# A change to a kernel

A Trainium2 kernel in raw Bass. Each change is traced through the code before it is run; then its result is given, and at the end why.

## The inputs

From the reference program:

~~~python
D_MODEL = 1024
BATCH = 1
SEQ = 512
DEPTH = 1
PLE_DIM = 256
D_FF = 2816
MLA_HEADS = 8
MLA_NOPE = 64
MLA_ROPE = 32
MLA_QK = MLA_NOPE + MLA_ROPE
MLA_V = 64
MLA_Q_RANK = 256
MLA_KV_RANK = 128
ROPE_THETA = 10000.0
DIFF_HEADS = 4
DIFF_QK = 64
DIFF_V = 2 * DIFF_QK
MIX_WIDTH = MLA_HEADS * MLA_V + DIFF_HEADS * DIFF_V
IN_SIZES = (MLA_Q_RANK, MLA_KV_RANK, MLA_ROPE,
            DIFF_HEADS * 2 * DIFF_QK, DIFF_HEADS * 2 * DIFF_QK, DIFF_HEADS * DIFF_V)
N_IN = sum(IN_SIZES)
IN_OFFSETS = [int(v) for v in np.cumsum(IN_SIZES)[:-1]]
Q_BLOCK = 128
EPS = 1e-6
CHUNK = 64
N_META = 16
HEAD_DIM = 64
ROPE_DIM = HEAD_DIM // 4
ROPE_THETA_2 = 500000.0
SB_HEADS = 8
DSA_HEADS = 8
KV_LATENT = 128
NOPE_DIM = HEAD_DIM - ROPE_DIM
IDX_HEADS = 8
IDX_DIM = 64
TOPK_MAX = 256
N_GROUPS = 4
EXP_PER_GROUP = 8
N_EXPERTS = N_GROUPS * EXP_PER_GROUP
TOP_E = 2
D_EXPERT = 512
EXPERT_BLOCK = 128
NORM_EPS = 1e-6
SB_W = SB_HEADS * HEAD_DIM
DSA_W = DSA_HEADS * HEAD_DIM
def setup_inputs(seed=0):
    out = dict(first_inputs(seed))
    for name, value in second_inputs(seed + 1).items():
        if name != "x":
            out[name + "_2"] = value
    return out
def setup_inputs(seed=0):
    import zlib
    import numpy as np
    out = dict(_drawn_inputs(seed))
    spreads = {}
    factors = {'g_ffn1': 2.9,
     'g_q_lat': 8.0,
     'g_kv_lat': 4.904,
     'g_mla_q': 8.0,
     'g_mla_k': 7.337,
     'g_diff_q': 3.609,
     'g_diff_k': 3.032,
     'g_diff_sub': 3.057,
     'g_ffn2': 3.96,
     'g_ple_in': 6.951,
     'b_ple_gate': 6.067,
     'g_ple_out': 3.373,
     'norm_mix_g_2': 3.454,
     'b_group_2': 48.168,
     'b_router_2': 41.064,
     'norm_final_g_2': 8.1,
     'norm_ffn_g_2': 8.0}
    for name, (base, spread) in spreads.items():
        noise = np.random.default_rng([zlib.crc32(name.encode()), seed]).standard_normal(out[name].shape)
        drawn = base * np.exp(spread * noise) if base else spread * noise
        out[name] = __import__('jax').numpy.asarray(drawn.astype(out[name].dtype))
    for name, factor in factors.items():
        out[name] = (out[name] * factor).astype(out[name].dtype)
    return out
~~~

## The kernel

This version passes the check below. Parts that the changes do not touch are left out, as marked.

~~~python
from contextlib import ExitStack
import numpy as np
import concourse.bass as bass
from concourse import mybir
from concourse.bass import ds
F32 = mybir.dt.float32
I32 = mybir.dt.int32
U32 = mybir.dt.uint32
ALU = mybir.AluOpType
ACT = mybir.ActivationFunctionType
# ... lines 11 to 17 stand in the diff
S2 = S1 + META
FF = 2816
FT = FF // P
TOK_TILES = [(0, 128), (128, 128), (256, 128), (384, 128), (512, 16)]
# ... lines 22 to 25 left out
MLA_SCALE = 96 ** -0.5
HEAD_SCALE = 64 ** -0.5
# ... lines 28 to 37 left out
    def psum(self, PS, bank, lo=0, hi=P):
# ... lines 39 to 45 left out
    def matmul(self, nc, PS, bank, lhsT, rhs, start, stop, lo=0, m=P):
        for c in range(self.cuts):
            last = nc.tensor.matmul(PS[lo:lo + m, bank + c, 0:self.n], lhsT,
                                    rhs[:, c * self.n:(c + 1) * self.n], start=start, stop=stop)
        return last
G1 = Geometry(S1, 1)
G2 = Geometry(S2, 2)
class Seen:
    def __init__(self):
        self.n = 0
    def after(self, k=1):
        self.n += k
        return self.n
class Ring:
    def __init__(self):
        self.next, self.loads, self.uses = 0, [0, 0], [0, 0]
    def chunk(self, dmas=1):
        s = self.next
        self.next ^= 1
        self.loads[s] += 16 * dmas
        self.uses[s] += 1
        return s, self.loads[s], self.uses[s]
    def looped(self, i, k, dmas=1):
        s = self.next ^ k
        return s, i * (16 * dmas) + (self.loads[s] + 16 * dmas), i + (self.uses[s] + 1)
    def loop_over(self, count, dmas=1):
        for s in range(2):
            self.loads[s] += 16 * dmas * count
            self.uses[s] += count
SHAPE_CONSTS = (("ident", P), ("tri", P), ("before", P), ("strict", P), ("negdiag", P), ("bd64", P), ("bd32", P),
# ... lines 76 to 81 left out
def gain_columns(inputs):
# ... lines 83 to 87 left out
    for x in ("q", "k"):
        gain = np.asarray(inputs["g_mla_" + x])[0]
        got[f"mla_{x}_nope"], got[f"mla_{x}_rope"] = columns(gain[:64], 2), columns(gain[64:], 4)
    bias = np.concatenate([np.asarray(inputs["b_group_2"])[0], np.asarray(inputs["b_router_2"])[0]])
    got["router_bias"] = np.tile(bias[None], (P, 1))
    for n, _ in GAINS[-4:]:
# ... lines 94 to 119 left out
    c["c_cos1"] = np.tile(np.cos(ang).T, (4, 1)).astype(f)
    c["c_sin1"] = np.tile(np.sin(ang).T, (4, 1)).astype(f)
# ... lines 122 to 148 left out
def program(nc, I, out, dbg=None, stop=99):
    ctx = ExitStack()
    with ctx:
        HT0, XN0, WS0, CONST0 = 0, 4224, 8448, 14592
        WORK0, WORDS = 16512, 53200
        M = ctx.enter_context(nc.sbuf_tensor("M", [P, WORDS], F32))
        PS = ctx.enter_context(nc.psum_tensor("PS", [P, 8, 512], F32))
        def at(off, *shape, rows=(0, P), dt=None):
            size = int(np.prod(shape))
            assert off + size <= WORDS, (off, size)
            ap = M[rows[0]:rows[1], off:off + size]
            if dt is not None:
                ap = ap.bitcast(dt)
            if len(shape) == 2:
                return ap.rearrange("p (a b) -> p a b", b=shape[1])
            if len(shape) == 3:
                return ap.rearrange("p (a b c) -> p a b c", b=shape[1], c=shape[2])
            return ap
        hT = at(HT0, KD, S2)
        h1 = hT[:, :, META:S2]
        xnT = at(XN0, KD, S2)
        slots = [at(WS0 + 3072 * s, 3072) for s in range(2)]
        def slot(s, off, *shape):
            return at(WS0 + 3072 * s + off, *shape)
# ... lines 173 to 177 left out
        C = {n: const(w) for n, w in SHAPE_CONSTS}
# ... lines 179 to 182 left out
        ones, lam_tmp, neg_lam, eps_col = const(P), const(8), const(1), const(1)
        def sem(name):
            return ctx.enter_context(nc.semaphore(name))
        consts_in = sem("consts_in")
        ones_set = sem("ones_set")
        stage_done = sem("stage_done")
        w_ready = [sem(f"w_ready{s}") for s in range(2)]
        w_used = [sem(f"w_used{s}") for s in range(2)]
        out_done = sem("out_done")
        WORKERS = 4
        stage_no = {}
        def stage(eng, name):
            n = stage_no[name] = stage_no.get(name, 0) + 1
            eng.drain().then_inc(stage_done, 1)
            eng.wait_ge(stage_done, WORKERS * n)
# ... lines 198 to 205 left out
        def sems(*names):
            return [sem(n) for n in names]
# ... lines 208 to 214 left out
        credits = [(w_used[0], 1), (w_used[1], 1), (tp_free, 2), (ffh_ready, 2), (acc_free, 2)]
        rings = {e: Ring() for e in ("pe", "act", "dve", "pool", "sp")}
# ... lines 217 to 219 left out
        def after(e, s, k=1):
            count(e, s)
            return seen[e][id(s)].after(k)
# ... lines 223 to 225 left out
        LN = "natural_log"
        def norm_pe(pe, G):
            for a in range(KD):
                pe.wait_ge(sq_ready, after("pe", sq_ready))
                last = G.matmul(nc, PS, 6, ones, xnT[:, a, 0:G.T], a == 0, a == KD - 1)
            last.then_inc(ss_ready, 1)
        def norm_act(act, G, src):
            for a in range(KD):
                nc.scalar.activation(xnT[:, a, 0:G.T], src[:, a, :], ACT.Square).then_inc(sq_ready, 1)
            nc.scalar.preload_act_table_set(LN)
            act.wait_ge(ss_ready, after("act", ss_ready))
            nc.scalar.activation(G.row(lnv[:, 0:G.T]), G.psum(PS, 6), ACT.Ln, bias=eps_col, scale=1.0 / D)
            act.drain()
            nc.scalar.activation(rstd[:, 0:G.T], lnv[:, 0:G.T], ACT.Exp, scale=-0.5).then_inc(rstd_ready, 1)
        def norm_dve(dve, G, src, gain, dest=None, signal=True):
            dest = xnT if dest is None else dest
            dve.wait_ge(rstd_ready, after("dve", rstd_ready))
            for a in range(KD):
                last = nc.vector.scalar_tensor_tensor(dest[:, a, 0:G.T], src[:, a, :], gain[:, a:a + 1],
                                                      rstd[:, 0:G.T], ALU.mult, ALU.mult)
                if signal:
                    last.then_inc(xn_ready, 1)
# ... lines 248 to 270 left out
        def residual_dve(dve, scale):
            ring = rings["dve"]
            with dve.Fori(0, KD // 2) as i:
                for k in range(2):
                    s, ready, use = ring.looped(i, k)
# ... lines 276 to 282 left out
        def ffn_sp(sp, gate, up, down):
            ring = rings["sp"]
            with sp.Fori(0, FT // 2) as i:
                for k in range(2):
                    s, ready, use = ring.looped(i, k, 2)
# ... lines 288 to 293 left out
        def ffn_pe(pe):
# ... lines 295 to 298 left out
            with pe.Fori(0, FT // 2) as i:
                for k in range(2):
                    s, ready, use = ring.looped(i, k, 2)
# ... lines 302 to 325 left out
        def ffn_dve(dve):
            ring, base = rings["dve"], count("dve", sg_ready)
            with dve.Fori(0, FT // 2) as i:
                for k in range(2):
                    s, ready, use = ring.looped(i, k, 2)
# ... lines 331 to 340 left out
        def load_pe(pe):
# ... lines 342 to 344 left out
            for a in range(KD):
                pe.wait_ge(tp_free, after("pe", tp_free))
# ... lines 347 to 349 left out
        def load_dve(dve):
            nc.vector.memset(ones, 1.0)
            nc.vector.memset(eps_col, EPS).then_inc(ones_set, 1)
            for a in range(KD):
                dve.wait_ge(tp_ready, after("dve", tp_ready))
                nc.vector.tensor_copy(h1[:, a, :], PS[:, a % 2, :]).then_inc(tp_free, 1)
        cos1, sin1 = at(WORK0, S1), at(WORK0 + 512, S1)
        QT, KT = at(WORK0 + 1024, 8, S1), at(WORK0 + 5120, 8, S1)
        V1 = at(WORK0 + 9216, 4, S1)
        QD, KDf = at(WORK0 + 11264, 4, S1), at(WORK0 + 13312, 4, S1)
        VD = at(WORK0 + 15360, 4, S1)
        qlat, kvlat, krope = at(WORK0 + 17408, 2, S1), at(WORK0 + 18432, S1), at(WORK0 + 18944, S1)
        SQ, RS = at(WORK0 + 19456, 4, S1), at(WORK0 + 21504, 4, S1)
        T1, T2 = at(WORK0 + 23552, 2, S1), at(WORK0 + 24576, 2, S1)
# ... lines 364 to 376 stand in the diff
            for c, (cols, parts) in enumerate(((256, ((0, 0, P), (1, P, P))), (160, ((2, 0, P), (3, P, 32))))):
                s, ready, use = ring.chunk()
                pe.wait_ge(w_ready[s], ready)
                w = slot(s, 0, KD, cols)
                for bank, lo, m in parts:
                    for a in range(KD):
                        if bank == 0:
                            pe.wait_ge(xn_ready, tiles + a + 1)
# ... lines 385 to 399 stand in the diff
                act.wait_ge(w_used[s], use + 1)
                for t, m in tiles:
# ... lines 402 to 422 stand in the diff
                                               ALU.mult, ALU.mult)
            nc.vector.scalar_tensor_tensor(kvlat, PS[:, 2, :], g["g_kv_lat"], RS[:, 2, :], ALU.mult, ALU.mult)
            nc.vector.scalar_tensor_tensor(krope[0:32, :], PS[0:32, 3, :], g["mla_k_rope"][0:32], RS[0:32, 3, :],
# ... lines 426 to 607 stand in the diff
                sp.dma_start(slot(s, 0, KD, 256), w_in[:, :, 1440 + 256 * c:1696 + 256 * c]).then_inc(w_ready[s], 16)
        PM1, PTM, OSM = at(WORK0 + 17408, 3, S1), at(WORK0 + 18944, 3, S1), at(WORK0 + 20480, 2, S1)
        BIASD = at(WORK0 + 21504, 4, 896)
        XD, PTD, OSD = at(WORK0 + 25088, 6, S1), at(WORK0 + 28160, 3, S1), at(WORK0 + 29696, 2, S1)
        MNEG, MSUM, MREC = at(WORK0 + 33728, 32), at(WORK0 + 33760, 32), at(WORK0 + 33792, 32)
        DMIN, DSUM, DREC, DMIX = (at(WORK0 + 33824 + 32 * k, 32) for k in range(4))
        s_ready, nm_ready, p_ready, pt_ready, pt_copied, m_av, m_os = sems(
# ... lines 615 to 625 left out
        def mla_heads_pe(pe):
# ... lines 627 to 642 left out
            def values(n):
# ... lines 644 to 825 left out
        def sub_pe(pe):
            for h in range(4):
                pe.wait_ge(n_sq, h + 1)
                nc.tensor.matmul(PS[:, h, :], ones, SQ[:, h, :], start=True, stop=True).then_inc(n_ss, 1)
        def sub_act(act):
            for h in range(4):
                nc.scalar.activation(SQ[:, h, :], mixT[:, 4 + h, 0:S1], ACT.Square).then_inc(n_sq, 1)
            nc.scalar.preload_act_table_set(LN)
            for h in range(4):
                act.wait_ge(n_ss, h + 1)
                nc.scalar.activation(RS[:, h, :], PS[:, h, :], ACT.Ln, bias=eps_col, scale=1.0 / P)
            act.drain()
            for h in range(4):
                nc.scalar.activation(RS[:, h, :], RS[:, h, :], ACT.Exp, scale=-0.5).then_inc(n_rs, 1)
        def sub_dve(dve):
            nc.vector.tensor_scalar(stat[:, 20:21], g["g_diff_sub"], 1.0 - LAMBDA_INIT, None, ALU.mult)
            dve.drain()
            for h in range(4):
                dve.wait_ge(n_rs, h + 1)
                nc.vector.scalar_tensor_tensor(mixT[:, 4 + h, 0:S1], mixT[:, 4 + h, 0:S1], stat[:, 20:21],
                                               RS[:, h, :], ALU.mult, ALU.mult)
        def mix1_sp(sp):
# ... lines 848 to 885 stand in the diff
            residual_dve(dve, 1.0); stage(dve, "dve")
        prow, pT = at(WORK0, 4, 256), at(WORK0 + 1024, 2, S1)
        pproj, pgate = at(WORK0 + 2048, KD, S1), at(WORK0 + 6144, 2, S1)
        pterm = at(WORK0 + 7168, 2, S1)
        pload, pt_proj, pt_projfree, pgate_ready = sems("pload", "pt_proj", "pt_projfree", "pgate_ready")
        ptp, ptp_out = sems("ptp", "ptp_out")
        credits += [(pt_projfree, 2)]
        def ple_sp(sp):
            ring = rings["sp"]
            sp.wait_ge(stage_done, WORKERS * PLE_STAGE)
            sp.dma_start(prow, I["p"][0].rearrange("(t p) d -> p t d", p=P)).then_inc(pload, 16)
            s, ready, use = ring.chunk()
            sp.wait_ge(w_used[s], use)
            sp.dma_start(slot(s, 0, 2, D), I["w_ple_proj"].rearrange("(a p) n -> p a n", p=P)).then_inc(w_ready[s], 16)
            residual_sp(sp, "w_ple_gate", KD)
        def ple_pe(pe):
# ... lines 902 to 908 left out
            s, ready, use = ring.chunk()
# ... lines 910 to 923 left out
        def ple_act(act):
# ... lines 925 to 929 left out
            with act.Fori(0, KD // 2) as i:
                for k in range(2):
                    s, ready, use = ring.looped(i, k)
                    act.wait_ge(w_used[s], use + 1)
                    act.wait_ge(pgate_free, i * 2 + (k + 1))
                    nc.scalar.activation(pgate[:, k:k + 1, :], PS[:, 4 + k:5 + k, :], ACT.Sigmoid,
                                         bias=g["b_ple_gate"][:, ds(i * 2 + k, 1)]).then_inc(pgate_ready, 1)
# ... lines 937 to 967 left out
        VA = at(WORK0 + 5280, 5, S1)
# ... lines 969 to 1166 left out
        def spans(kt, lo=None):
# ... lines 1168 to 1533 left out
        def gates_sp(sp):
            ring = rings["sp"]
            with sp.Fori(0, 4) as i:
                for k in range(2):
                    s, ready, use = ring.looped(i, k, 4)
# ... lines 1539 to 1545 left out
        def gates_pe(pe):
            ring = rings["pe"]
            with pe.Fori(0, 4) as i:
                for k in range(2):
                    s, ready, use = ring.looped(i, k, 4)
# ... lines 1551 to 1572 left out
        def gates_dve(dve):
            ring = rings["dve"]
            with dve.Fori(0, 4) as i:
                for k in range(2):
                    s, ready, use = ring.looped(i, k, 4)
# ... lines 1578 to 1589 left out
        wo_in, hn_ready, hn_free = sems("wo_in", "hn_ready", "hn_free")
# ... lines 1591 to 1603 left out
        def out_act(act):
            for n, (t, lo, w, half) in enumerate(HN_JOBS):
                act.wait_ge(hn_ready, n + 1)
                nc.scalar.activation(HN[0:w, t, 512 * half:512 * half + 512], PS[0:w, n % 2, :], ACT.Copy).then_inc(hn_free, 1)
# ... lines 1608 to 1614 stand in the diff
                nc.gpsimd.memset(t, 0.0)
            pool.drain().then_inc(zeroed, 1)
            proj2_pool(pool); stage(pool, "pool")
# ... lines 1618 to 1621 left out
        def mix2_pe(pe):
            norm_pe(pe, G2); proj2_pe(pe); stage(pe, "pe")
# ... lines 1624 to 1679 left out
        rw_in, ss_set, rs5, un_ready, u_stored = sems("rw_in", "ss_set", "rs5", "un_ready", "u_stored")
        ut_ready, ut_out, lg_ready = sems("ut_ready", "ut_out", "lg_ready", )
        ge_in, ge_out, ex_in, ex_out = sems("ge_in", "ge_out", "ex_in", "ex_out")
        e_onehot, e_counted, slots_ready, buf_ready = sems("e_onehot", "e_counted", "slots_ready", "buf_ready")
        w1_in, w3_in, w2_in = ([sem(f"{n}{k}") for k in range(2)] for n in ("w1_in", "w3_in", "w2_in"))
        g_in, y_st = sems("g_in", "y_st")
        x_tp, x_cp, h_one, h_done, h_silu, h_mul, h_tp, h_cp, y_done, y_cp = sems(
            "x_tp", "x_cp", "h_one", "h_done", "h_silu", "h_mul", "h_tp", "h_cp", "y_done", "y_cp")
        comb_in, frs, fout = [sem(f"comb_in{t}") for t in range(5)], sem("frs"), sem("fout")
        gfin_in, rows_stored, y_zeroed = sems("gfin_in", "rows_stored", "y_zeroed")
        hsum = sem("hsum")
        credits += [(ut_out, 2)]
        ZERO = at(WORK0 + 12800, D)
        def zero_rows_pool(pool):
            nc.gpsimd.memset(ZERO, 0.0)
            pool.drain()
            for c in range(2):
                lo = (BASE + 8 * c) * P
                pool.dma_start(y_dram[lo:lo + 8 * P, :].rearrange("(c p) d -> p c d", p=P),
# ... lines 1699 to 1705 stand in the diff
        def route_act(act):
            act.wait_ge(ss_set, 1)
            act.dma_start(u_dram[S2:S2 + 1, :], CMP[0:1, 0:D]).then_inc(u_stored, 16)
            for t, (lo, w) in enumerate(TOK_TILES):
                nc.scalar.activation(JUNK[0:w], HN[0:w, t, :], ACT.Square, accum_out=C5["ss"][0:w, t:t + 1])
                act.drain()
            nc.scalar.activation(C5["rs"], C5["ss"], ACT.Ln, bias=eps_col, scale=1.0 / D)
            act.drain()
            nc.scalar.activation(C5["rs"], C5["rs"], ACT.Exp, scale=-0.5).then_inc(rs5, 1)
# ... lines 1715 to 1718 left out
            nc.scalar.activation(GE, GE, ACT.Exp).then_inc(ge_out, 1)
            act.wait_ge(ex_in, 1)
            nc.scalar.activation(C5["ex"], C5["ex"], ACT.Exp).then_inc(ex_out, 1)
# ... lines 1722 to 1739 left out
                    nc.tensor.matmul(PS[:, 0, 32 * t:32 * t + 32], C["before"] if b == t else ones, ES[:, b, :],
                                     start=b == 0, stop=b == t)
# ... lines 1742 to 1751 left out
        def route_dve(dve):
# ... lines 1753 to 1774 left out
            G, EG = LG[:, :, 0:4], LG[:, :, 4:36].rearrange("p t (g e) -> p t g e", g=4)
# ... lines 1776 to 1866 left out
        def experts_sp(sp):
            def pair(i, experts):
# ... lines 1869 to 1874 left out
                sp.wait_ge(y_done, i)
                for k in range(2):
                    sp.dma_start(W2B[k], expert("w2_2", experts[k], 4)).then_inc(w2_in[k], 16)
            for k in range(2):
# ... lines 1879 to 1890 stand in the diff
                                      for k in range(2)])
        def expert(name, e, tiles):
            w = I[name][e:e + 1] if isinstance(e, int) else I[name][ds(e, 1)]
            return w.rearrange("o (p a) n -> p (o a) n", p=P)
        credits += [(x_tp, 1), (h_mul, 1), (y_cp, 1), (y_st, 1)]
        def experts_pool(pool):
            def gather(b):
                nc.gpsimd.tensor_copy(IDX, BT[:, b:b + 1] if isinstance(b, int) else BT[:, ds(b, 1)])
# ... lines 1899 to 1956 left out
        def experts_act(act):
            nc.scalar.preload_act_table_set(SILU)
            pairs = pairs_of(act)
# ... lines 1960 to 2010 left out
                nc.vector.scalar_tensor_tensor(CG[2 * t][0:w], HN[0:w, t, :], C5["rs"][0:w, t:t + 1], GFIN[0:w],
                                               ALU.mult, ALU.mult).then_inc(fout, 1)
        def final_act(act):
            for t, (lo, w) in enumerate(TOK_TILES):
                act.wait_ge(hsum, t + 1)
                nc.scalar.activation(JUNK[0:w], HN[0:w, t, :], ACT.Square, accum_out=C5["ss"][0:w, t:t + 1])
                act.drain()
                nc.scalar.activation(C5["rs"][0:w, t:t + 1], C5["ss"][0:w, t:t + 1], ACT.Ln, bias=eps_col[0:w],
                                     scale=1.0 / D)
                act.drain()
                nc.scalar.activation(C5["rs"][0:w, t:t + 1], C5["rs"][0:w, t:t + 1], ACT.Exp, scale=-0.5).then_inc(frs, 1)
        OUT_DMAS = 5
# ... lines 2023 to 2029 stand in the diff
                first = META if t == 0 else 0
                if out is not None:
                    sp.dma_start(out[0, lo + first - META:lo + w - META, :], CG[2 * t][first:w]).then_inc(out_done, 16)
# ... lines 2033 to 2054 left out
        def _(pool):
# ... lines 2056 to 2064 left out
        def _(pe):
# ... lines 2066 to 2076 left out
        def _(act):
# ... lines 2078 to 2088 left out
        def _(dve):
# ... lines 2090 to 2101 left out
        def _(sp):
# ... lines 2103 to 2125 left out
    I = {n: nc.dram_tensor(n, a.shape, F32, kind="ExternalInput").ap() for n, a in arrays.items()}
# ... lines 2127 to 2135 left out
    for name, width in (("w_q_up", 96), ("w_kv_up", 128)):
# ... lines 2137 to 2143 left out
~~~

## The check

Each version is built for the chip and then run in the instruction-level simulator with its race detector on. The run must end, and the outputs must be finite and agree with the reference within bounds. A version can fail by a data race, a semaphore race, a deadlock, NaN or inf, wrong values, a read of memory that it has not written, or a refusal by the build. The simulator fills memory that was never written with NaN and refuses most reads of bytes that still belong to an earlier tile. The race detector takes semaphore waits and drains, with what follows from them, as order. Queue order serves between TensorE's matmuls and transposes, except in the row-tile case below; on another engine it does not order a compute instruction's write after an earlier compute instruction's read, whatever the distance. It also counts as data races, when nothing orders them, two engines on one PSUM bank and 32-partition quadrant, reads included; two matmuls from different row tiles of one tiling mode into one bank and quadrant; and two Pool instructions in which different Q7 cores both read or both write the same 16 partitions, the cores being counted from each operand's start partition. A wait on an engine's compute instruction covers its earlier compute instructions. Most reads of SBUF or PSUM bytes last written under another tensor's name are refused, padding included.

## Change 1, to the kernel above

~~~diff
--- before.py
+++ after.py
@@ -11,7 +11,7 @@
 AX = mybir.AxisListType.X
 P = 128
 D = 1024
-PLE_STAGE = 9
+PLE_STAGE = 8
 KD = D // P
 S1 = 512
 META = 16
@@ -364,13 +364,31 @@
         dist = at(WORK0 + 32768, 896)
         stat = at(WORK0 + 33664, 64)
         mixT = xnT
+        WQ, WKV = at(WORK0 + 27648, 2, 768), at(WORK0 + 29184, D)
+        T3 = at(WORK0 + 30208, 2, S1)
         lat_sq, lat_ss, lat_rs, lat_x, lat_rot = sems("lat_sq", "lat_ss", "lat_rs", "lat_x", "lat_rot")
         j_proj, j_sq, j_ss, j_rs, j_x, j_rot, j_out = sems("j_proj", "j_sq", "j_ss", "j_rs", "j_x", "j_rot", "j_out")
-        v_ready, v_free = sems("v_ready", "v_free")
-        tables_in = sem("tables_in")
-        credits += [(j_out, 2), (v_free, 2)]
-        LAT = ((0, 0, P, 256), (2, 2, P, 128), (3, 3, 32, 32))
-        def lat_pe(pe):
+        v_ready, v_free, tables_in, wqkv_in = sems("v_ready", "v_free", "tables_in", "wqkv_in")
+        lam_dot, lam_exp = sems("lam_dot", "lam_exp")
+        LAT = ((0, 4, (0, P), 256), (2, 5, (0, P), 128), (3, 3, (32, 64), 32))
+        def diff_pair(h):
+            return [dict(kind="d", h=h, gain=g[f"g_diff_{'qk'[k]}"], groups="bd64", width=64,
+                         dests=[(0, P, (KDf if k else QD)[:, h, :])]) for k in range(2)]
+        def query_jobs(pairs):
+            return [dict(kind="q", lo=P * n, gain=g["mla_q_nope"], groups="bd64", width=64,
+                         dests=[(0, 64, QT[0:64, 2 * n, :]), (64, P, QT[0:64, 2 * n + 1, :])]) for n in pairs]
+        def key_jobs(pairs):
+            return [dict(kind="k", lo=P * n, gain=g["mla_k_nope"], groups="bd64", width=64,
+                         dests=[(0, 64, KT[0:64, 2 * n, :]), (64, P, KT[0:64, 2 * n + 1, :])]) for n in pairs]
+        def rope_jobs():
+            return [dict(kind="q", lo=512 + P * n, gain=g["mla_q_rope"], groups="bd32", width=32, rope=True,
+                         dests=[(32 * m, 32 * m + 32, QT[64:96, 4 * n + m, :]) for m in range(4)]) for n in range(2)]
+        ROUNDS = [diff_pair(0), diff_pair(1), query_jobs((0, 1)), query_jobs((2, 3)), diff_pair(2), rope_jobs(),
+                  key_jobs((0, 1)), diff_pair(3), key_jobs((2, 3))]
+        ROPE_ROUND = 5
+        def round_bank(r):
+            return (6, 0, 2)[r % 3]
+        def proj1_pe(pe):
             ring = rings["pe"]
             tiles = count("pe", xn_ready)
             after("pe", xn_ready, KD)
@@ -385,15 +403,89 @@
                         last = nc.tensor.matmul(PS[0:m, bank, :], w[:, a, lo:lo + m], xnT[:, a, 0:S1],
                                                 start=a == 0, stop=a == KD - 1)
                 last.then_inc(w_used[s], 1)
+            chunk_of = {}
+            def project(r, k):
+                job = ROUNDS[r][k]
+                bank = round_bank(r) + k
+                if r >= 3:
+                    pe.wait_ge(j_out, 2 * (r - 3) + k + 1)
+                elif r > 0:
+                    pe.wait_ge(lat_x, 1)
+                if job["kind"] == "d":
+                    if k == 0:
+                        chunk_of[r] = ring.chunk(2)
+                        s, ready, _ = chunk_of[r]
+                        pe.wait_ge(w_ready[s], ready)
+                    s, ready, _ = chunk_of[r]
+                    for a in range(KD):
+                        last = nc.tensor.matmul(PS[:, bank, :], slot(s, k * KD * P, KD, P)[:, a, :], xnT[:, a, 0:S1],
+                                                start=a == 0, stop=a == KD - 1)
+                else:
+                    pe.wait_ge(wqkv_in, 32)
+                    pe.wait_ge(lat_x, 1)
+                    if job["kind"] == "q":
+                        for a in range(2):
+                            last = nc.tensor.matmul(PS[:, bank, :], WQ[:, a, job["lo"]:job["lo"] + P], qlat[:, a, :],
+                                                    start=a == 0, stop=a == 1)
+                    else:
+                        last = nc.tensor.matmul(PS[:, bank, :], WKV[:, job["lo"]:job["lo"] + P], kvlat, start=True,
+                                                stop=True)
+                last.then_inc(j_proj, 1)
+            def sums(r):
+                if r > 0:
+                    pe.wait_ge(j_rs, 2 * r)
+                if r == ROPE_ROUND + 1:
+                    pe.wait_ge(j_out, 2 * r)
+                for k, job in enumerate(ROUNDS[r]):
+                    pe.wait_ge(j_sq, 2 * r + k + 1)
+                    last = nc.tensor.matmul(PS[:, 4 + k, :], C[job["groups"]], SQ[:, 2 * (r % 2) + k, :], start=True,
+                                            stop=True)
+                    if k == 0 and r in chunk_of:
+                        last.then_inc(w_used[chunk_of[r][0]], 1)
+                last.then_inc(j_ss, 1)
+            project(0, 0)
             pe.wait_ge(lat_sq, 4)
             nc.tensor.matmul(PS[:, 4, :], ones, SQ[:, 0, :], start=True, stop=False)
             nc.tensor.matmul(PS[:, 4, :], ones, SQ[:, 1, :], start=False, stop=True)
             nc.tensor.matmul(PS[:, 5, :], ones, SQ[:, 2, :], start=True, stop=True)
-            nc.tensor.matmul(PS[0:32, 6, :], ones[0:32, 0:32], SQ[0:32, 3, :], start=True, stop=True).then_inc(lat_ss, 1)
+            nc.tensor.matmul(PS[32:64, 3, :], ones[0:32, 0:32], SQ[0:32, 3, :], start=True, stop=True).then_inc(lat_ss, 1)
+            project(0, 1)
             pe.wait_ge(lat_x, 1)
-            nc.tensor.matmul(PS[0:32, 7, :], C["rot32"][0:32, 0:32], krope[0:32, :],
+            nc.tensor.matmul(PS[64:96, 3, :], C["rot32"][0:32, 0:32], krope[0:32, :],
                              start=True, stop=True).then_inc(lat_rot, 1)
-        def lat_act(act):
+            for r in range(len(ROUNDS)):
+                if r + 1 < len(ROUNDS):
+                    if r + 1 == 2:
+                        pe.wait_ge(lat_done, 1)
+                    for k in range(2):
+                        project(r + 1, k)
+                sums(r)
+                if r == ROPE_ROUND:
+                    for k in range(2):
+                        pe.wait_ge(j_x, k + 1)
+                        nc.tensor.matmul(PS[:, 4 + k, :], C["rot32"], T1[:, k, :], start=True,
+                                         stop=True).then_inc(j_rot, 1)
+            for t in range(4):
+                bank = round_bank(9 + t // 2) + t % 2
+                pe.wait_ge(j_out, 2 * (6 + t // 2) + t % 2 + 1)
+                nc.tensor.matmul(PS[:, bank, :], kvlat[:, t * P:(t + 1) * P], WKV[:, 512:1024], start=True,
+                                 stop=True).then_inc(v_ready, 1)
+            chunks = [ring.chunk() for c in range(2)]
+            for t in range(4):
+                bank = round_bank(11 + t // 2) + t % 2
+                if t < 2:
+                    pe.wait_ge(j_out, 16 + t + 1)
+                else:
+                    pe.wait_ge(v_free, t - 1)
+                for c, (s, ready, _) in enumerate(chunks):
+                    pe.wait_ge(w_ready[s], ready)
+                    for a in range(KD):
+                        last = nc.tensor.matmul(PS[:, bank, 256 * c:256 * c + 256], xnT[:, a, t * P:(t + 1) * P],
+                                                slot(s, 0, KD, 256)[:, a, :], start=a == 0, stop=a == KD - 1)
+                last.then_inc(v_ready, 1)
+            for s, _, _ in chunks:
+                pe.drain().then_inc(w_used[s], 1)
+        def proj1_act(act):
             ring = rings["act"]
             for tiles in (((0, P), (1, P)), ((2, P), (3, 32))):
                 s, ready, use = ring.chunk()
@@ -402,21 +494,62 @@
                     nc.scalar.activation(SQ[0:m, t, :], PS[0:m, t, :], ACT.Square).then_inc(lat_sq, 1)
             nc.scalar.preload_act_table_set(LN)
             act.wait_ge(lat_ss, 1)
-            for n, (buf, bank, m, width) in enumerate(LAT):
-                nc.scalar.activation(RS[0:m, buf, :], PS[0:m, 4 + n, :], ACT.Ln, bias=eps_col[0:m], scale=1.0 / width)
+            for buf, bank, (lo, hi), width in LAT:
+                nc.scalar.activation(RS[0:hi - lo, buf, :], PS[lo:hi, bank, :], ACT.Ln, bias=eps_col[lo:hi],
+                                     scale=1.0 / width)
             act.drain()
-            for buf, bank, m, width in LAT:
-                last = nc.scalar.activation(RS[0:m, buf, :], RS[0:m, buf, :], ACT.Exp, scale=-0.5)
+            for buf, bank, (lo, hi), width in LAT:
+                last = nc.scalar.activation(RS[0:hi - lo, buf, :], RS[0:hi - lo, buf, :], ACT.Exp, scale=-0.5)
             last.then_inc(lat_rs, 1)
-        def lat_dve(dve):
+            act.wait_ge(lam_dot, 1)
+            nc.scalar.activation(lam_tmp[:, 2:4], lam_tmp[:, 0:2], ACT.Exp).then_inc(lam_exp, 1)
+            def squares(r):
+                for k in range(2):
+                    act.wait_ge(j_proj, 2 * r + k + 1)
+                    if k == 0 and r >= 2:
+                        act.wait_ge(j_ss, r - 1)
+                    nc.scalar.activation(SQ[:, 2 * (r % 2) + k, :], PS[:, round_bank(r) + k, :],
+                                         ACT.Square).then_inc(j_sq, 1)
+            def roots(r):
+                nc.scalar.preload_act_table_set(LN)
+                act.wait_ge(j_ss, r + 1)
+                if r < 2:
+                    act.wait_ge(lat_x, 1)
+                else:
+                    act.wait_ge(j_out, 2 * r - 2)
+                for k, job in enumerate(ROUNDS[r]):
+                    nc.scalar.activation(RS[:, 2 * (r % 2) + k, :], PS[:, 4 + k, :], ACT.Ln, bias=eps_col,
+                                         scale=1.0 / job["width"])
+                act.drain()
+                for k in range(2):
+                    rs = RS[:, 2 * (r % 2) + k, :]
+                    nc.scalar.activation(rs, rs, ACT.Exp, scale=-0.5).then_inc(j_rs, 1)
+            squares(0)
+            for r in range(len(ROUNDS)):
+                if r + 1 < len(ROUNDS):
+                    squares(r + 1)
+                roots(r)
+            for t in range(4):
+                act.wait_ge(v_ready, t + 1)
+                nc.scalar.activation(V1[:, t, :], PS[:, round_bank(9 + t // 2) + t % 2, :], ACT.Copy).then_inc(v_free, 1)
+            for t in range(4):
+                act.wait_ge(v_ready, 4 + t + 1)
+                nc.scalar.activation(VD[:, t, :], PS[:, round_bank(11 + t // 2) + t % 2, :], ACT.Copy)
+            for dmas in (2, 2, 2, 2, 1, 1):
+                ring.chunk(dmas)
+        def proj1_dve(dve):
             ring = rings["dve"]
-            ring.chunk(), ring.chunk()
+            for dmas in (1, 1, 2, 2, 2, 2, 1, 1):
+                ring.chunk(dmas)
             for n in range(2):
                 nc.vector.tensor_tensor(T1[:, n, 0:64], g[f"lambda_q{n + 1}"], g[f"lambda_k{n + 1}"], ALU.mult)
             dve.drain()
             for n in range(2):
                 nc.vector.reduce_sum(lam_tmp[:, n:n + 1], T1[:, n, 0:64], axis=AX)
             dve.drain().then_inc(lam_dot, 1)
+            for gain in (g["mla_q_nope"], g["mla_q_rope"]):
+                nc.vector.tensor_scalar(gain, gain, MLA_SCALE, None, ALU.mult)
+            dve.drain()
             dve.wait_ge(lat_rs, 1)
             for n in range(2):
                 nc.vector.scalar_tensor_tensor(qlat[:, n, :], PS[:, n, :], g["g_q_lat"][:, n:n + 1], RS[:, 0, :],
@@ -426,182 +559,52 @@
                                            ALU.mult, ALU.mult).then_inc(lat_x, 1)
             dve.wait_ge(lat_rot, 1)
             dve.wait_ge(tables_in, 48)
-            nc.vector.tensor_tensor(T2[0:32, 0, :], PS[0:32, 7, :], sin1[0:32, :], ALU.mult)
+            nc.vector.tensor_tensor(T2[0:32, 0, :], PS[64:96, 3, :], sin1[64:96, :], ALU.mult).then_inc(lat_done, 1)
             nc.vector.tensor_tensor(T1[0:32, 0, :], krope[0:32, :], cos1[0:32, :], ALU.mult)
             dve.drain()
             for h in range(8):
                 nc.vector.tensor_tensor(KT[64:96, h, :], T1[0:32, 0, :], T2[0:32, 0, :], ALU.add)
             dve.wait_ge(lam_exp, 1)
             nc.vector.scalar_tensor_tensor(neg_lam, lam_tmp[:, 3:4], -LAMBDA_INIT, lam_tmp[:, 2:3], ALU.add, ALU.subtract)
-            for gain in (g["mla_q_nope"], g["mla_q_rope"]):
-                nc.vector.tensor_scalar(gain, gain, MLA_SCALE, None, ALU.mult)
-        lam_dot, lam_exp = sems("lam_dot", "lam_exp")
-        def job_pe(pe, jobs, n, end_chunk=None):
-            for k, job in enumerate(jobs):
-                pe.wait_ge(j_out, n + (k + 1))
-                if job.get("load"):
-                    pe.wait_ge(*job["load"])
-                for a, (lhsT, rhs) in enumerate(job["mms"]):
-                    last = nc.tensor.matmul(PS[:, k, :], lhsT, rhs, start=a == 0, stop=a == len(job["mms"]) - 1)
-                last.then_inc(j_proj, 1)
-            for k, job in enumerate(jobs):
-                pe.wait_ge(j_sq, n + (k + 1))
-                nc.tensor.matmul(PS[:, 4 + k, :], job["groups"], SQ[:, k, :], start=True, stop=True).then_inc(j_ss, 1)
-            if jobs[0].get("rope"):
+            dve.drain()
+            for r, jobs in enumerate(ROUNDS):
+                rope = r == ROPE_ROUND
                 for k, job in enumerate(jobs):
-                    pe.wait_ge(j_x, k + 1 + job["rope_no"])
-                    nc.tensor.matmul(PS[:, 6 + k, :], C["rot32"], T1[:, k, :], start=True, stop=True).then_inc(j_rot, 1)
-        def job_act(act, jobs, n):
-            for k, job in enumerate(jobs):
-                act.wait_ge(j_proj, n + (k + 1))
-                nc.scalar.activation(SQ[:, k, :], PS[:, k, :], ACT.Square).then_inc(j_sq, 1)
-            for k, job in enumerate(jobs):
-                nc.scalar.preload_act_table_set(LN)
-                act.wait_ge(j_ss, n + (k + 1))
-                act.wait_ge(j_out, n + (k + 1))
-                nc.scalar.activation(RS[:, k, :], PS[:, 4 + k, :], ACT.Ln, bias=eps_col, scale=1.0 / job["width"])
-                act.drain()
-                nc.scalar.activation(RS[:, k, :], RS[:, k, :], ACT.Exp, scale=-0.5).then_inc(j_rs, 1)
-        def job_dve(dve, jobs, n):
-            for k, job in enumerate(jobs):
-                dve.wait_ge(j_rs, n + (k + 1))
-                dests = [(0, P, T1[:, k, :])] if job.get("rope") else job["dests"]
-                for lo, hi, dest in dests:
-                    bank = PS[lo:hi, k, :] if len(dest.shape) == 2 else PS[lo:hi, k:k + 1, :]
-                    rs = RS[lo:hi, k, :] if len(dest.shape) == 2 else RS[lo:hi, k:k + 1, :]
-                    last = nc.vector.scalar_tensor_tensor(dest, bank, job["gain"][lo:hi], rs, ALU.mult, ALU.mult)
-                last.then_inc(j_x if job.get("rope") else j_out, 1)
-            for k, job in enumerate(jobs):
-                if job.get("rope"):
-                    dve.wait_ge(j_rot, k + 1 + job["rope_no"])
-                    nc.vector.tensor_tensor(T2[:, k, :], PS[:, 6 + k, :], sin1, ALU.mult)
-                    nc.vector.tensor_tensor(SQ[:, 2 + k, :], T1[:, k, :], cos1, ALU.mult)
+                    dve.wait_ge(j_rs, 2 * r + k + 1)
+                    for lo, hi, dest in ([(0, P, T1[:, k, :])] if rope else job["dests"]):
+                        last = nc.vector.scalar_tensor_tensor(dest, PS[lo:hi, round_bank(r) + k, :], job["gain"][lo:hi],
+                                                              RS[lo:hi, 2 * (r % 2) + k, :], ALU.mult, ALU.mult)
+                    last.then_inc(j_x if rope else j_out, 1)
+                if rope:
                     dve.drain()
-                    for lo, hi, dest in job["dests"]:
-                        last = nc.vector.tensor_tensor(dest, SQ[lo:hi, 2 + k, :], T2[lo:hi, k, :], ALU.add)
-                    last.then_inc(j_out, 1)
-        def mla_jobs(ring):
-            (sq_, rq, uq), (sk, rk, uk) = ring.chunk(), ring.chunk()
-            wq = slot(sq_, 0, 2, 768)
-            wkv = slot(sk, 0, D)
-            jobs = []
-            for pair in range(4):
-                jobs.append(dict(mms=[(wq[:, a, P * pair:P * pair + P],
-                                       qlat[:, a, :]) for a in range(2)], load=(w_ready[sq_], rq),
-                                 groups=C["bd64"], width=64, gain=g["mla_q_nope"],
-                                 dests=[(0, 64, QT[0:64, 2 * pair, :]), (64, P, QT[0:64, 2 * pair + 1, :])]))
-            for quad in range(2):
-                jobs.append(dict(mms=[(wq[:, a, 512 + P * quad:512 + P * quad + P],
-                                       qlat[:, a, :]) for a in range(2)],
-                                 groups=C["bd32"], width=32, gain=g["mla_q_rope"], rope=True, rope_no=0,
-                                 dests=[(32 * m, 32 * m + 32, QT[64:96, 4 * quad + m, :]) for m in range(4)]))
-            for pair in range(4):
-                jobs.append(dict(mms=[(wkv[:, P * pair:P * pair + P],
-                                       kvlat)], load=(w_ready[sk], rk),
-                                 groups=C["bd64"], width=64, gain=g["mla_k_nope"],
-                                 dests=[(0, 64, KT[0:64, 2 * pair, :]), (64, P, KT[0:64, 2 * pair + 1, :])]))
-            return jobs, (sq_, sk), wkv, (uq, uk)
-        MLA_JOBS = 10
-        def v_act(act, dest, n=S1):
-            k = after("act", v_ready)
-            act.wait_ge(v_ready, k)
-            nc.scalar.activation(dest, PS[:, 2 + (k - 1) % 2, 0:n], ACT.Copy).then_inc(v_free, 1)
-        def mla_proj_pe(pe):
-            jobs, (sq_, sk), wkv, _ = mla_jobs(rings["pe"])
-            pe.wait_ge(stage_done, WORKERS * stage_no["pe"])
-            for n in range(0, MLA_JOBS, 2):
-                job_pe(pe, jobs[n:n + 2], n)
-            values = wkv[:, 512:1024]
-            for t in range(4):
-                k = after("pe", v_free)
-                pe.wait_ge(v_free, k)
-                last = nc.tensor.matmul(PS[:, 2 + (k - 1) % 2, :], kvlat[:, t * P:(t + 1) * P], values,
-                                        start=True, stop=True)
-                last.then_inc(v_ready, 1)
-            pe.drain().then_inc(w_used[sq_], 1)
-            pe.drain().then_inc(w_used[sk], 1)
-        def diff_job(i, k, wap):
-            return dict(mms=[(wap[:, a, :], xnT[:, a, 0:S1]) for a in range(KD)], groups=C["bd64"], width=64,
-                        gain=g["g_diff_k"] if k else g["g_diff_q"],
-                        dests=[(0, P, (KDf if k else QD)[:, ds(i, 1), :])])
-        def diff_proj_pe(pe):
-            ring = rings["pe"]
-            with pe.Fori(0, 4) as i:
-                for k in range(2):
-                    s, ready, use = ring.looped(i, k)
-                    pe.wait_ge(w_ready[s], ready)
-                    pe.wait_ge(j_out, i * 2 + (MLA_JOBS + k + 1))
-                    for a in range(KD):
-                        last = nc.tensor.matmul(PS[:, k, :], slot(s, 0, KD, P)[:, a, :], xnT[:, a, 0:S1],
-                                                start=a == 0, stop=a == KD - 1)
-                    last.then_inc(w_used[s], 1)
-                for k in range(2):
-                    pe.wait_ge(j_sq, i * 2 + (MLA_JOBS + k + 1))
-                    nc.tensor.matmul(PS[:, 4 + k, :], C["bd64"], SQ[:, k, :], start=True, stop=True).then_inc(j_ss, 1)
-            ring.loop_over(4)
-            for c in range(2):
-                s, ready, use = ring.chunk()
-                pe.wait_ge(w_ready[s], ready)
-                for t in range(4):
-                    k = after("pe", v_free)
-                    pe.wait_ge(v_free, k)
-                    for a in range(KD):
-                        last = nc.tensor.matmul(PS[:, 2 + (k - 1) % 2, 0:256], xnT[:, a, t * P:(t + 1) * P],
-                                                slot(s, 0, KD, 256)[:, a, :], start=a == 0, stop=a == KD - 1)
-                    last.then_inc(v_ready, 1)
-                pe.drain().then_inc(w_used[s], 1)
-        def diff_proj_act(act):
-            ring = rings["act"]
-            with act.Fori(0, 4) as i:
-                for k in range(2):
-                    s, ready, use = ring.looped(i, k)
-                    act.wait_ge(w_used[s], use + 1)
-                    nc.scalar.activation(SQ[:, k, :], PS[:, k, :], ACT.Square).then_inc(j_sq, 1)
-                for k in range(2):
-                    nc.scalar.preload_act_table_set(LN)
-                    act.wait_ge(j_ss, i * 2 + (MLA_JOBS + k + 1))
-                    act.wait_ge(j_out, i * 2 + (MLA_JOBS + k + 1))
-                    nc.scalar.activation(RS[:, k, :], PS[:, 4 + k, :], ACT.Ln, bias=eps_col, scale=1.0 / 64)
-                    act.drain()
-                    nc.scalar.activation(RS[:, k, :], RS[:, k, :], ACT.Exp, scale=-0.5).then_inc(j_rs, 1)
-            ring.loop_over(4)
-            for c in range(2):
-                ring.chunk()
-                for t in range(4):
-                    v_act(act, VD[:, t, 256 * c:256 * c + 256], 256)
-        def diff_proj_dve(dve):
-            ring = rings["dve"]
-            with dve.Fori(0, 4) as i:
-                for k in range(2):
-                    dve.wait_ge(j_rs, i * 2 + (MLA_JOBS + k + 1))
-                    nc.vector.scalar_tensor_tensor((KDf if k else QD)[:, ds(i, 1), :], PS[:, k:k + 1, :],
-                                                   g["g_diff_k"] if k else g["g_diff_q"], RS[:, k:k + 1, :],
-                                                   ALU.mult, ALU.mult).then_inc(j_out, 1)
-            ring.loop_over(4)
-            ring.chunk(), ring.chunk()
+                    for k, job in enumerate(jobs):
+                        nc.vector.tensor_tensor(T3[:, k, :], T1[:, k, :], cos1, ALU.mult)
+                        dve.wait_ge(j_rot, k + 1)
+                        nc.vector.tensor_tensor(T2[:, k, :], PS[:, 4 + k, :], sin1, ALU.mult)
+                        dve.drain()
+                        for lo, hi, dest in job["dests"]:
+                            last = nc.vector.tensor_tensor(dest, T3[lo:hi, k, :], T2[lo:hi, k, :], ALU.add)
+                        last.then_inc(j_out, 1)
+        lat_done, = sems("lat_done")
         def proj1_sp(sp):
             ring = rings["sp"]
-            sp.wait_ge(stage_done, WORKERS * 2)
-            sp.dma_start(cos1, I["c_cos1"]).then_inc(tables_in, 16)
-            sp.dma_start(sin1, I["c_sin1"]).then_inc(tables_in, 16)
+            sp.dma_start(WQ, I["w_q_up"].rearrange("(a p) n -> p a n", p=P)).then_inc(wqkv_in, 16)
+            sp.dma_start(WKV, I["w_kv_up"]).then_inc(wqkv_in, 16)
             sp.dma_start(dist, I["c_dist"]).then_inc(tables_in, 16)
             w_in = I["w_in"].rearrange("(a p) n -> p a n", p=P)
             for lo, cols in ((0, 256), (256, 160)):
                 s, ready, use = ring.chunk()
                 sp.wait_ge(w_used[s], use)
                 sp.dma_start(slot(s, 0, KD, cols), w_in[:, :, lo:lo + cols]).then_inc(w_ready[s], 16)
-            s, ready, use = ring.chunk()
-            sp.wait_ge(w_used[s], use)
-            sp.dma_start(slot(s, 0, 2, 768), I["w_q_up"].rearrange("(a p) n -> p a n", p=P)).then_inc(w_ready[s], 16)
-            s, ready, use = ring.chunk()
-            sp.wait_ge(w_used[s], use)
-            sp.dma_start(slot(s, 0, D), I["w_kv_up"]).then_inc(w_ready[s], 16)
-            with sp.Fori(0, 4) as i:
-                for k in range(2):
-                    s, ready, use = ring.looped(i, k)
-                    sp.wait_ge(w_used[s], use)
-                    sp.dma_start(slot(s, 0, KD, P), w_in[:, :, ds(i * P + (416 + 512 * k), P)]).then_inc(w_ready[s], 16)
-            ring.loop_over(4)
+            sp.wait_ge(stage_done, WORKERS * 2)
+            sp.dma_start(cos1, I["c_cos1"]).then_inc(tables_in, 16)
+            sp.dma_start(sin1, I["c_sin1"]).then_inc(tables_in, 16)
+            for h in range(4):
+                s, ready, use = ring.chunk(2)
+                sp.wait_ge(w_used[s], use)
+                for k in range(2):
+                    lo = 416 + 512 * k + h * P
+                    sp.dma_start(slot(s, k * KD * P, KD, P), w_in[:, :, lo:lo + P]).then_inc(w_ready[s], 16)
             for c in range(2):
                 s, ready, use = ring.chunk()
                 sp.wait_ge(w_used[s], use)
@@ -848,38 +851,24 @@
             proj1_sp(sp)
             residual_sp(sp, "w_out", KD)
         def mix1_pool(pool):
-            stage(pool, "pool"); stage(pool, "pool")
+            stage(pool, "pool")
             diff_bias_pool(pool); stage(pool, "pool")
             stage(pool, "pool")
             stage(pool, "pool"); stage(pool, "pool")
         def mix1_pe(pe):
-            norm_pe(pe, G1); lat_pe(pe); stage(pe, "pe")
-            mla_proj_pe(pe); diff_proj_pe(pe); stage(pe, "pe")
+            norm_pe(pe, G1); proj1_pe(pe); stage(pe, "pe")
             mla_heads_pe(pe); stage(pe, "pe")
             diff_heads_pe(pe); stage(pe, "pe")
             sub_pe(pe); stage(pe, "pe")
             residual_pe(pe, KD, lambda a: mixT[:, a, 0:S1]); stage(pe, "pe")
         def mix1_act(act):
-            norm_act(act, G1, h1); lat_act(act)
-            act.wait_ge(lam_dot, 1)
-            nc.scalar.activation(lam_tmp[:, 2:4], lam_tmp[:, 0:2], ACT.Exp).then_inc(lam_exp, 1)
-            stage(act, "act")
-            jobs, _, _, _ = mla_jobs(rings["act"])
-            for n in range(0, MLA_JOBS, 2):
-                job_act(act, jobs[n:n + 2], n)
-            for t in range(4):
-                v_act(act, V1[:, t, :])
-            diff_proj_act(act); stage(act, "act")
+            norm_act(act, G1, h1); proj1_act(act); stage(act, "act")
             mla_heads_act(act); stage(act, "act")
             diff_heads_act(act); stage(act, "act")
             sub_act(act); stage(act, "act")
             rings["act"].loop_over(KD // 2); stage(act, "act")
         def mix1_dve(dve):
-            norm_dve(dve, G1, h1, g["g_mix"]); lat_dve(dve); stage(dve, "dve")
-            jobs, _, _, _ = mla_jobs(rings["dve"])
-            for n in range(0, MLA_JOBS, 2):
-                job_dve(dve, jobs[n:n + 2], n)
-            diff_proj_dve(dve); stage(dve, "dve")
+            norm_dve(dve, G1, h1, g["g_mix"]); proj1_dve(dve); stage(dve, "dve")
             mla_heads_dve(dve); stage(dve, "dve")
             diff_heads_dve(dve); stage(dve, "dve")
             sub_dve(dve); stage(dve, "dve")
@@ -1608,7 +1597,7 @@
         def mix2_sp(sp):
             proj2_sp(sp)
             gates_sp(sp)
-            sp.wait_ge(stage_done, WORKERS * 16)
+            sp.wait_ge(stage_done, WORKERS * 15)
             sp.dma_start(WO, I["w_o_2"].rearrange("(a p) n -> p a n", p=P)).then_inc(wo_in, 16)
         def mix2_pool(pool):
             for t in (KRW, WUK):
@@ -1699,7 +1688,7 @@
                                ZERO.unsqueeze(1).to_broadcast([P, 8, D])).then_inc(y_zeroed, 16)
             pool.wait_ge(y_zeroed, 16 * 2)
         def route_sp(sp):
-            sp.wait_ge(stage_done, WORKERS * 17)
+            sp.wait_ge(stage_done, WORKERS * 16)
             sp.dma_start(GROW, I["norm_ffn_g_2"].to_broadcast([P, D])).then_inc(rw_in, 16)
             sp.dma_start(RW[:, :, 0:4], wcols("w_group_2", 0, 4)).then_inc(rw_in, 16)
             sp.dma_start(RW[:, :, 4:36], wcols("w_router_2", 0, 32)).then_inc(rw_in, 16)
@@ -1879,12 +1868,12 @@
                 sp.dma_start(W1B[k], expert("w1_2", BASE * k, KD)).then_inc(w1_in[k], 16)
             for k in range(2):
                 sp.dma_start(W3B[k], expert("w3_2", BASE * k, KD)).then_inc(w3_in[k], 16)
-            sp.wait_ge(stage_done, WORKERS * 18)
+            sp.wait_ge(stage_done, WORKERS * 17)
             for k in range(2):
                 sp.dma_start(W2B[k], expert("w2_2", BASE * k, 4)).then_inc(w2_in[k], 16)
             with sp.Fori(1, BASE - 1) as i:
                 pair(i, (i, i + BASE))
-            sp.wait_ge(stage_done, WORKERS * 19)
+            sp.wait_ge(stage_done, WORKERS * 18)
             last = sp.value_load(PAIRS_I[0:1, 1:2], min_val=1, max_val=SPILL + 1)
             with sp.Fori(0, last) as i:
                 pair(i + (BASE - 1), [sp.value_load(EBI[0:1, k, ds(i, 1)], min_val=0, max_val=EXPERTS - 1)
@@ -2023,7 +2012,7 @@
         def moe_sp(sp):
             route_sp(sp)
             experts_sp(sp)
-            sp.wait_ge(stage_done, WORKERS * 20)
+            sp.wait_ge(stage_done, WORKERS * 19)
             sp.dma_start(GFIN, I["norm_final_g_2"].rearrange("(o n) -> o n", o=1).to_broadcast([P, D])).then_inc(gfin_in, 16)
             for t, (lo, w) in enumerate(TOK_TILES):
                 sp.wait_ge(fout, t + 1)
~~~

### Trace

1. The hunks, in order.
- `PLE_STAGE` goes from 9 to 8.
- New SBUF: `WQ`, `WKV`, `T3`. New semaphores: `wqkv_in`, `lat_done`. The initial credits for `j_out` and `v_free` go.
- `LAT` moves the rope sum to `PS[32:64, 3]`. `ROUNDS` lists nine pairs of jobs, and `round_bank` rotates 6, 0, 2.
- PE: `project`, `sums`, the rotations and the values merge into `proj1_pe`.
- ACT: `squares`, `roots` and the value copies. DVE: gain scaling comes earlier, then the rounds.
- SP: resident loads, two latent chunks, the tables, four two-DMA chunks, two value chunks.
- Mix1 loses one stage on every worker. Later SP stage waits drop by one.

2. Stage counts. PE formerly ran latent, projection, MLA, differential, sub and residual; it now runs five stages. Pool runs 1+1+1+2 = 5, and ACT and DVE also run five. Constants 9, 16, 17, 18, 19, 20 become 8, 15, 16, 17, 18, 19. `diff_bias_pool` follows one stage and still overlaps the MLA heads. Its `BIASD` covers RS, T1 and the first half of T2, which are finished by then. The counts agree.

3. Space, relative to WORK0: T2 ends at 25600, WQ is 27648..29184, WKV 29184..30208, T3 30208..31232, dist 32768..33664. Nothing overlaps inside the stage. WQ, WKV and dist now load before the stage-2 wait. Whether the first FFN uses those words is in left-out lines, and no printed buffer of that stage lies there.

4. Does the weight ring agree? SP's DMA counts per chunk are 1,1,2,2,2,2,1,1. PE takes two single chunks, `chunk(2)` in rounds 0,1,4,7, then two singles. DVE lists the same eight, and ACT takes two and then `(2, 2, 2, 2, 1, 1)`. Each chunk gets one `w_used`: the latent ones from their last matmul, the differential ones from the `k == 0` sum, the last two from drains. Matmuls complete in order as the Trainium skill's TensorE page states, so the k=0 sum covers both projections. Each wait asks for all 32 of a two-DMA load. The ring balances.

5. Latent banks. `project(0, 0)` writes bank 6 without a bank wait. The norm's Ln read it, then came `rstd_ready`, DVE's norm and `xn_ready`, all eight of which PE has waited for. Bank 7 has no user this stage. Banks 4 and 5 receive latent sums after `lat_sq` 4.

6. Is bank 3 shared unsafely? Krope occupies 0:32, its sum 32:64, its rotation 64:96. The 32-row operands all start at row 0, so the small matmuls use one row tile. The Trainium skill's PSUM page gives clearing of bits, not data, per bank and written quadrant, and the sum writes only 32:64, so krope survives the sum. The rotation waits `lat_x`, after ACT's reads and DVE's krope read. DVE reads 64:96 with `sin1[64:96, :]`, the same values as rows 0:32 because the table is tiled four times. `project(2, k)` is preceded by `pe.wait_ge(lat_done, 1)`, the increment on that read. Closed.

7. ACT latent roots use input and bias at 32:64 and write RS[0:32, 3]. DVE then reads krope and RS both at 0:32. Each SBUF start is a quadrant start. Lambda: DVE drains before `lam_dot`, ACT writes columns 2:4, and `lam_exp` precedes `neg_lam`. The MLA query gains are scaled once and drained before use.

8. Rounds 0 to 2. Round 1 writes banks 0 and 1 after `lat_x`; qlat has been read. ACT runs squares(0), squares(1), roots(0). Squares(1) needs `j_proj` 4, which PE issues before sums(0). Roots(0) needs `j_ss` 1 and `lat_x`. PE's sums(1) then waits `j_rs` 2, protecting banks 4 and 5. `j_ss` rises once per round, matching `r + 1`. SQ halves alternate: squares(2) waits `j_ss` 1, when round 0's sums are done. Squares(0) and (1) follow ACT's `lat_ss` wait, so the latent SQ reads are over.

9. Middle trips. Round 3 uses banks 6 and 7 after `j_out` 1 and 2. Round 4 uses 0 and 1 after 3 and 4. Could DVE still read RS when roots(4) writes rows 0 and 1? It waits `j_out` 6, so rounds 0..2 are done, including the round-2 readers. Roots(3) waits 4, covering round 1. ACT's Ln pair drains before both Exp, so either `j_rs` proves both sum banks read.

10. Rope round 5, banks 2 and 3. PE issues project(6) after `j_out` 7 and 8, sums(5), then rotations into 4 and 5 after `j_x` 1 and 2. Each `j_x` follows roots(5), hence both Ln reads. DVE drains T1, writes T3, waits `j_rot`, writes T2, drains, adds. Its two SBUF inputs start at the same `lo`. PE's sums(6) waits `j_out` 12, so bank 4 and 5 reads by DVE are over. Earlier DVE reads of T1 and T2 for KT ended with a drain.

11. Can round 5 deadlock? DVE needs `j_rs` 12 from roots(5), which follows squares(6), which needs `j_proj` 14 from project(6), already issued. Rotations need only `j_x`. Project(7) needs `j_out` 10, and squares(7) comes before roots(6), whose `j_ss` 7 needs `j_out` 12. Roots(7) also needs 12. Nothing in this chain waits on a later item.

12. Last round and values. Project(8) takes banks 2,3 at `j_out` 11 and 12. V1 takes 6,7,0,1 at 13..16. VD takes 2,3 at 17 and 18, then 6,7 at `v_free` 1 and 2; only ACT's copies of those banks raise them. The total `j_out` is nine rounds of two, 18, so each is reached. Each VD bank holds two completed 256-column groups; the second start clears bits, not data, and nothing accumulates on the first half again. V1 width is 512, equal to `WKV[:, 512:1024]`.

13. Tables and resident weights. DVE waits `tables_in` 48 for three DMAs, and PE waits `wqkv_in` 32 for both. `lat_done` is assigned after the function text but before its body is called. Whether the removed `v_act` is called elsewhere lies in left-out lines.

14. Weighing. The riskiest new access is DVE's rotation read of banks 4 and 5 between ACT's roots(5) and PE's sums(6); `if r == ROPE_ROUND + 1: pe.wait_ge(j_out, 2 * r)` closes it. The bank-3 reuse is closed by `lat_done`. What remains is the early load into words whose FFN use is unprinted. The forecast is a pass.

Verdict before the run: it passes the check (chance of passing: 80 in 100).

### Result

The version passed the check. It also gave the right result on a Trainium2 chip.

## Why change 1 passed

A near version failed with a semaphore race:

~~~text
SemaphoreRace: PE (I-483) waits for semaphore $103 w_ready0 >= 448, which can be met by SP (I-6560) (incremented it to 448) and also by SP (I-6561) (incremented it to 464): on hardware the wait may pass after either.
~~~

From that version to this one:

~~~diff
--- before.py
+++ after.py
@@ -414,5 +414,5 @@
                 if job["kind"] == "d":
                     if k == 0:
-                        chunk_of[r] = ring.chunk()
+                        chunk_of[r] = ring.chunk(2)
                         s, ready, _ = chunk_of[r]
                         pe.wait_ge(w_ready[s], ready)
@@ -536,10 +536,10 @@
                 act.wait_ge(v_ready, 4 + t + 1)
                 nc.scalar.activation(VD[:, t, :], PS[:, round_bank(11 + t // 2) + t % 2, :], ACT.Copy)
-            for _ in range(6):
-                ring.chunk()
+            for dmas in (2, 2, 2, 2, 1, 1):
+                ring.chunk(dmas)
         def proj1_dve(dve):
             ring = rings["dve"]
-            for _ in range(8):
-                ring.chunk()
+            for dmas in (1, 1, 2, 2, 2, 2, 1, 1):
+                ring.chunk(dmas)
             for n in range(2):
                 nc.vector.tensor_tensor(T1[:, n, 0:64], g[f"lambda_q{n + 1}"], g[f"lambda_k{n + 1}"], ALU.mult)
@@ -577,4 +577,5 @@
                     last.then_inc(j_x if rope else j_out, 1)
                 if rope:
+                    dve.drain()
                     for k, job in enumerate(jobs):
                         nc.vector.tensor_tensor(T3[:, k, :], T1[:, k, :], cos1, ALU.mult)
~~~

The easiest place to break was the weight ring. SP now fills each differential slot with two DMAs, both `.then_inc(w_ready[s], 16)`, so a fill adds 32 to one semaphore.

PE's `chunk_of[r] = ring.chunk(2)` makes `pe.wait_ge(w_ready[s], ready)` ask for both. ACT and DVE advance their counts by the same amounts: `(2, 2, 2, 2, 1, 1)` after two single chunks, and `(1, 1, 2, 2, 2, 2, 1, 1)`.

In the near version PE counted one DMA. Its wait for `w_ready0 >= 448` could be met by I-6560 (to 448) or by I-6561 (to 464). These are likely the two DMAs of one differential fill. PE could start with half of the slot unproven.

The message supplies the rule that such a wait is a race. The Trainium skill's DMA page adds that two DMAs in flight sharing a semaphore can meet the first's count before its data has all landed. The full count of 464 closes this, and SP's `sp.wait_ge(w_used[s], use)` holds back the next fill.

The near diff also adds a `dve.drain()` between the write of `T1` and its read into `T3`. The near run did not reach a report on it. What its absence alone does is not run.

The trace in hindsight. The forecast was right. Step 4 decided it: it matched SP's 1,1,2,2,2,2,1,1 against PE, ACT and DVE, and saw that "Each wait asks for all 32 of a two-DMA load". Step 10 covered the `T1` drain.

Step 5 is false in "Bank 7 has no user this stage". `round_bank(0) + 1` is 7, so `project(0, 1)` writes it. Rounds 3 and 6 use banks 6 and 7 too, as do two V1 tiles and two VD tiles. The outcome is unharmed. `project(0, 1)` has no bank wait, but nothing printed uses bank 7 earlier in this stage, and the later writes to it wait on `j_out` or `v_free`.

Step 3 left the early loads of `WQ`, `WKV` and `dist` open on left-out FFN lines, and step 13 left other callers of `v_act` open. The pass settles both for the simulator; the separate chip run gave the right result.

To carry over. When a ring slot's fill is split into two DMAs on one semaphore, check that every engine's copy of the ring count advances by both, and that the consumer waits for the full sum.
